# A change to a kernel

A Trainium2 kernel in raw Bass. Each change is traced through the code before it is run; then its result is given, and at the end why.

## The inputs

From the reference program:

~~~python
D_MODEL = 1024
BATCH = 1
SEQ = 512
DEPTH = 2
DEC_BATCH = 8
DEC_SEQ = 8
PAST_LEN = 1024
PAGE_SIZE = 128
MIX_WIDTH = D_MODEL
HEAD_DIM = 64
NSA_HEADS = 8
NSA_KV_HEADS = 2
NSA_GROUP = NSA_HEADS // NSA_KV_HEADS
NSA_WIDTH = NSA_HEADS * HEAD_DIM
KV_WIDTH = NSA_KV_HEADS * HEAD_DIM
CMP_STRIDE = 16
CMP_BLOCK = 2 * CMP_STRIDE
CMP_HIDDEN = 4 * HEAD_DIM
SLC_BLOCK = 64
SLC_TOP_N = 16
WINDOW = 512
SLC_QBLK = 64
WIN_QBLK = 128
FORCED_SCORE = 1.0e4
N_KV_SLOTS = 4
HG_WIDTH = MIX_WIDTH - NSA_WIDTH
HG_HEADS = 4
HG_DK = HG_WIDTH // HG_HEADS
HG_DV = HG_DK
HG_CHUNK = 32
D_FF = 4 * D_MODEL
ROPE_THETA = 10000.0
EPS = 1e-6
PROJ_SIZES = [NSA_WIDTH] + [KV_WIDTH] * 6 + [3 * NSA_HEADS] + [HG_WIDTH] * 4
IN_WIDTH = sum(PROJ_SIZES)
kernel_name = 'nsa_hgrn2_parallel_hybrid_step'
_drawn_inputs = setup_inputs
def setup_inputs(seed: int = 0) -> dict:
    key = jax.random.key(seed)
    ks = jax.random.split(key, 24)
    n_pages = PAST_LEN // PAGE_SIZE
    n_used = DEC_BATCH * n_pages
    n_pool = n_used + n_used // 4
    win_buf = min(WINDOW, PAST_LEN)
    def nrm(k, shape, scale):
        return scale * jax.random.normal(k, shape, jnp.float32)
    def gain(k, shape):
        return 1.0 + nrm(k, shape, 0.02)
    page_table = jax.random.permutation(ks[5], n_pool)[:n_used].reshape(DEC_BATCH, n_pages).astype(jnp.int32)
    return {
        'x_prompt': nrm(ks[0], (BATCH, SEQ, D_MODEL), 1.0),
        'x_sample': nrm(ks[1], (DEC_BATCH, DEC_SEQ, D_MODEL), 1.0),
        'cache_nsa_kv': nrm(ks[2], (DEPTH, n_pool, PAGE_SIZE, N_KV_SLOTS, NSA_KV_HEADS, HEAD_DIM), 1.0),
        'cache_win_kv': nrm(ks[3], (DEPTH, DEC_BATCH, win_buf, 2, NSA_KV_HEADS, HEAD_DIM), 1.0),
        'state_hgrn': nrm(ks[4], (DEPTH, DEC_BATCH, HG_HEADS, HG_DK, HG_DV), 0.5),
        'page_table': page_table,
        'attn_norm_g': gain(ks[6], (DEPTH, D_MODEL)),
        'w_in': nrm(ks[7], (DEPTH, D_MODEL, IN_WIDTH), D_MODEL ** -0.5),
        'q_norm_g': gain(ks[8], (DEPTH, HEAD_DIM)),
        'k_norm_g': gain(ks[9], (DEPTH, 3, HEAD_DIM)),
        'cmp_pos': nrm(ks[10], (DEPTH, 2, CMP_BLOCK, HEAD_DIM), 0.1),
        'cmp_w1': nrm(ks[11], (DEPTH, 2, CMP_BLOCK * HEAD_DIM, CMP_HIDDEN), (CMP_BLOCK * HEAD_DIM) ** -0.5),
        'cmp_b1': nrm(ks[12], (DEPTH, 2, CMP_HIDDEN), 0.01),
        'cmp_w2': nrm(ks[13], (DEPTH, 2, CMP_HIDDEN, HEAD_DIM), CMP_HIDDEN ** -0.5),
        'hg_lb_param': nrm(ks[14], (DEPTH, HG_WIDTH), 0.1),
        'hg_norm_g': gain(ks[15], (DEPTH, HG_DV)),
        'w_out': nrm(ks[16], (DEPTH, MIX_WIDTH, D_MODEL), MIX_WIDTH ** -0.5),
        'mlp_norm_g': gain(ks[17], (DEPTH, D_MODEL)),
        'w_up': nrm(ks[18], (DEPTH, D_MODEL, D_FF), D_MODEL ** -0.5),
        'w_down': nrm(ks[19], (DEPTH, D_FF, D_MODEL), D_FF ** -0.5),
    }
def setup_inputs(seed=0):
    import zlib
    import numpy as np
    out = dict(_drawn_inputs(seed))
    spreads = {}
    factors = {'q_norm_g': 8.0, 'k_norm_g': 3.837, 'cmp_b1': 8.0, 'hg_norm_g': 6.23, 'mlp_norm_g': 3.662}
    for name, (base, spread) in spreads.items():
        noise = np.random.default_rng([zlib.crc32(name.encode()), seed]).standard_normal(out[name].shape)
        drawn = base * np.exp(spread * noise) if base else spread * noise
        out[name] = jnp.asarray(drawn.astype(out[name].dtype))
    for name, factor in factors.items():
        out[name] = (out[name] * factor).astype(out[name].dtype)
    return out
~~~

## The kernel

This version passes the check below. Parts that the changes do not touch are left out, as marked.

~~~python
from contextlib import ExitStack
import numpy as np
import concourse.bass as bass
from concourse import mybir
F32 = mybir.dt.float32
F32R = mybir.dt.float32r
I32 = mybir.dt.int32
U32 = mybir.dt.uint32
ALU = mybir.AluOpType
ACT = mybir.ActivationFunctionType
AX = mybir.AxisListType.X
P = 128
DM = 1024
KC = DM // P
SEQ = 512
NB = 8
DT = 8
NS = NB * DT
# ... lines 19 to 23 left out
HD = 64
NH = 8
NKV = 2
NG = NH // NKV
PAST = 1024
# ... lines 29 to 31 left out
CH = 32
NCK = P // CH
WINB = 512
# ... lines 35 to 38 left out
NCP = SEQ // CST
# ... lines 40 to 49 left out
def _constants():
# ... lines 51 to 78 left out
    new = own & (np.arange(DT)[None, None, None] <= t[:, None, None, None])
# ... lines 80 to 93 left out
def build(nc, x_prompt, x_sample, cache_nsa_kv, cache_win_kv, state_hgrn, page_table,
# ... lines 95 to 98 left out
    with ExitStack() as ctx:
# ... lines 100 to 102 left out
        def sem(name):
            if name not in sems:
                if not free:
                    owned.append(ctx.enter_context(nc.semaphore(f"{name}_{len(owned)}")))
                    free.append(owned[-1])
                sems[name] = free.pop()
            return sems[name]
# ... lines 110 to 131 left out
        psum = ctx.enter_context(nc.psum_tensor("bank", [P, 8 * 512], F32))
        bank = [psum[:, i * 512:(i + 1) * 512] for i in range(8)]
# ... lines 134 to 140 left out
        def const(name, rows=P):
            o, w = CONST_W[name]
            return cst[0:rows, o:o + w]
        ident, ones, ones64 = const("ident"), const("ones"), const("ones64")
# ... lines 145 to 147 left out
        def bc(ap, n):
            return ap.unsqueeze(2).to_broadcast([ap.shape[0], ap.shape[1], n])
# ... lines 150 to 315 left out
        def feature_product(pe, out, S, i, w, cols, ah, al, n, operand=None):
# ... lines 317 to 326 left out
        def first_products(pe, banks, S, i, w, done, counts, operand=None):
# ... lines 328 to 384 left out
        def layer(l):
# ... lines 386 to 413 left out
            PB = 6
# ... lines 415 to 441 left out
            with nc.Block() as block:
# ... lines 443 to 509 left out
                def _(act):
# ... lines 511 to 534 left out
                    def keep_tokens(G, x):
# ... lines 536 to 541 left out
                        src = bank[2 + u % PB]
# ... lines 543 to 562 left out
                    def head_factors(x, n):
                        act.wait_ge(sem("qk_summed"), n)
                        step(act, act.activation(x, x, ACT.Ln, bias=eps, scale=1.0 / HD), "act_done")
                        act.activation(x, x, ACT.Exp, scale=-0.5).then_inc(sem("qk_rstd"), 1)
# ... lines 567 to 578 left out
                    def sigmoids(h):
# ... lines 580 to 584 left out
                        for t in (t0, t3, t6):
                            act.activation(t, t, ACT.Exp, scale=-1.0).then_inc(done, 1)
                        act.activation(t1, t1, ACT.Exp, scale=-1.0).then_inc(done, 1)
                        for i, t in enumerate((t0, t3, t6)):
                            act.wait_ge(done, n + i + 1)
                            act.activation(t, t, ACT.Ln, bias=one).then_inc(done, 1)
                        act.wait_ge(done, n + 5)
                        act.activation(t2, t0, ACT.Exp, scale=-1.0).then_inc(done, 1)
                    def forget(h):
# ... lines 594 to 597 left out
                        act.activation(t0, t0, ACT.Exp).then_inc(done, 1)
                        act.activation(t3, t3, ACT.Exp).then_inc(done, 1)
                        act.activation(hg[:, h, :], t6, ACT.Exp).then_inc(done, 1)
                        act.wait_ge(done, n + 9)
                        act.activation(t0, t0, ACT.Ln, bias=one).then_inc(done, 1)
                    def decays(h):
# ... lines 604 to 607 left out
                        act.activation(t0, t6, ACT.Exp).then_inc(done, 1)
                        act.activation(t2, t6, ACT.Exp, scale=-1.0).then_inc(done, 1)
                        act.activation(kd[:, h, :], kd[:, h, :], ACT.Exp).then_inc(done, 1)
                        act.activation(dec[:, h, :], dec[:, h, :], ACT.Exp).then_inc(done, 1)
# ... lines 612 to 634 left out
                def _(dve):
# ... lines 636 to 643 left out
                    dve.tensor_tensor(xs, XT[:, :, SEQ:N], bc(par[:, G_ATTN:G_ATTN + KC], NS), ALU.mult).then_inc(sem("xs_made"), 1)
# ... lines 645 to 698 left out
                    def sum_heads(i, x, r):
                        dve.wait_ge(sem("qk_squared"), i + 1)
                        dve.tensor_reduce(r, x.rearrange("p (h d) -> p h d", d=HD), AX, ALU.add).then_inc(sem("qk_summed"), 1)
# ... lines 702 to 749 left out
            QR = HT_[:, 0:TT * 512].rearrange("p (t c) -> p t c", t=TT)
# ... lines 751 to 754 left out
            with nc.Block() as block:
# ... lines 756 to 780 left out
                def _(pe):
# ... lines 782 to 793 left out
                    def updates(t):
# ... lines 795 to 797 left out
                        for h in range(HH):
                            for j in range(NCK):
                                rr = slice(j * CH, (j + 1) * CH)
# ... lines 801 to 803 left out
                    def sample_updates(s):
# ... lines 805 to 807 left out
                        for h in (2 * s, 2 * s + 1):
                            for g in range(2):
                                rr = slice(g * CH, (g + 1) * CH)
# ... lines 811 to 829 left out
                    def sample_outputs(s):
# ... lines 831 to 842 left out
                        for h in (2 * s, 2 * s + 1):
                            r0 = h % 2 * NS
                            ins = pe.matmul(bank[3][r0:r0 + NS, :], aTs[:, h], VmS[:, h], start=False, stop=True,
                                            skip_group_check=True)
# ... lines 847 to 887 left out
                def _(act):
                    def keep_kd(t):
# ... lines 890 to 892 left out
                        act.activation(kdt, bank[1].rearrange("p (h e) -> p h e", h=HH), ACT.Copy).then_inc(sem("hg_kd_kept"), 1)
# ... lines 894 to 928 left out
                def _(dve):
# ... lines 930 to 933 left out
                    def masked(t):
                        dve.wait_ge(sem("hg_scores"), t + 1)
                        if t >= 2:
                            dve.wait_ge(sem("hg_o_done"), t - 1)
                        dve.copy_predicated(aTm[t % 2], const("hgmask").bitcast(U32).unsqueeze(1).to_broadcast([P, HH, P]),
                                            bank[0].rearrange("p (h n) -> p h n", h=HH)).then_inc(sem("hg_masked"), 1)
# ... lines 940 to 982 left out
                    def finish(t):
                        dve.wait_ge(sem("hg_out_turned"), t + 1 + (t >= 2))
                        c = tokens_of(t)
                        dve.scalar_tensor_tensor(OT[:, HH:KC, c], bank[3].rearrange("p (h n) -> p h n", h=HH), col(G_HG),
                                                 hg[:, :, c], ALU.mult, ALU.mult).then_inc(sem("hg_finished"), 1)
# ... lines 988 to 1006 left out
                def _(pool):
                    clear_numbers(pool, over)
                    for h in range(HH):
                        pool.tensor_tensor(VmS[:, h], hi_tok[0:NS, NT, h * P:(h + 1) * P].unsqueeze(1).to_broadcast([NS, 4, P]),
                                           bc(const("batch", NS), P), ALU.mult).then_inc(sem("hg_apart"), 1)
# ... lines 1012 to 1017 left out
            QT = cut(NG * N).rearrange("p (g n) -> p g n", g=NG)
# ... lines 1019 to 1040 left out
            CU = [(k, p) for k in range(2) for p in range(4)]
            cut = cutter(R1)
            KCT = cut(NCALL)
            VC = cut(4 * P).rearrange("p (a c) -> p a c", a=4)
# ... lines 1045 to 1054 left out
            NP_ = NB // 2
# ... lines 1056 to 1060 left out
            QD = [QT[:, k, 0:SEQ].rearrange("p (b r) -> p b r", b=NB) for k in range(2)]
            sBD = QT[:, 2, 0:SEQ].rearrange("p (a c) -> p a c", a=NP_)
            ssT = QT[:, 3, 0:SEQ].rearrange("p (a r) -> p a r", a=NP_)
# ... lines 1064 to 1070 left out
            oA = cut(NP_ * HD).rearrange("p (a d) -> p a d", a=NP_)
            DMk = cut(NP_ * 16).rearrange("p (a j) -> p a j", a=NP_)
            gateR = cut(NP_ * 3).rearrange("p (a b) -> p a b", a=NP_)
            sm = cut(32)
            srs = cut(64)
# ... lines 1076 to 1115 left out
            with nc.Block() as block:
# ... lines 1117 to 1141 left out
                def _(pe):
                    for u, (k, t) in enumerate(TURNS):
# ... lines 1144 to 1146 left out
                        for g in range(n):
                            src = (q_tok, QR)[k][0:r, t, g * P:(g + 1) * P] if k < 2 else ktok[g][0:r, t, :]
# ... lines 1149 to 1161 left out
                    def turn_probs(n):
                        t, b, g = AU[n]
                        for v in range(NKV):
                            pe.wait_ge(sem("probs_scaled"), 2 * n + v + 1)
                            if n >= 1:
                                pe.wait_ge(sem(f"probsT_kept{v}"), n)
                            for j in range(t + 1):
                                ins = pe.transpose(bank[4 + v][:, j * P:(j + 1) * P],
                                                   probs[n % 4][:, v * 512 + j * P:v * 512 + (j + 1) * P], ident)
                            ins.then_inc(sem(f"probs_turned{v}"), 1)
                    def values(n):
# ... lines 1173 to 1178 left out
                        for j in range(t + 1):
                            for v in range(NKV):
                                ins = pe.matmul(bank[6 + i % 2][v * HD:(v + 1) * HD, g * P:(g + 1) * P],
# ... lines 1182 to 1184 left out
                                                skip_group_check=True)
# ... lines 1186 to 1193 left out
                def keep_turn(eng, u):
# ... lines 1195 to 1197 left out
                    src = bank[u % 4][:, 0:n * r].rearrange("p (g n) -> p g n", g=n)
# ... lines 1199 to 1203 left out
                def keep_probsT(eng, n, v):
# ... lines 1205 to 1208 left out
                    src, dst = bank[4 + v][:, 0:w], probsT[n % 2][:, v * 512:v * 512 + w]
# ... lines 1210 to 1212 left out
                def _(act):
                    act.activation(gate, win_tok[:, :, 256:WINW], ACT.Exp, scale=-1.0).then_inc(sem("gate_exp"), 1)
                    for u in range(0, len(TURNS), 2):
                        keep_turn(nc.scalar, u)
                    for n in range(NA + LAG + 2):
                        if LAG <= n < NA + LAG:
                            keep_probsT(nc.scalar, n - LAG, 0)
                        if n < NA:
# ... lines 1221 to 1227 left out
                            for v in range(NKV):
                                act.activation(probs[n % 4][:, v * 512:v * 512 + w], bank[2 * (n % 2) + v][:, 0:w], ACT.Exp,
                                               bias=nmax[:, 2 * n + v:2 * n + v + 1],
                                               accum_out=rsum[:, 2 * n + v:2 * n + v + 1]).then_inc(sem("probs_made"), 1)
                        m = n - LAG - 2
                        if m >= 0 and m % (2 * NG) == 2 * NG - 1:
                            t = AU[m][0]
                            act.wait_ge(sem("valued"), m + 1)
                            act.activation(OTN[:, :, t * P:(t + 1) * P], bank[6 + (NT - 1 - t) % 2].rearrange(
                                "p (g q) -> p g q", g=NG), ACT.Copy).then_inc(sem("o_kept"), 1)
# ... lines 1238 to 1299 left out
            def outputs(pe, w):
# ... lines 1301 to 1309 left out
                pe.wait_ge(sem("gelu_done"), w + 1)
# ... lines 1311 to 1328 left out
            def gelu_x(act, w):
# ... lines 1330 to 1336 left out
                for t, f in ((cu, ACT.Square), (cx, ACT.Identity)):
                    for h in range(2):
                        ins = act.activation(hidden_of(w, t)[:, h], hidden_heads(w, h), f,
                                             bias=par[:, P_HB + 2 * k + h:P_HB + 2 * k + h + 1])
# ... lines 1341 to 1353 left out
            def gelu_product(dve, w):
# ... lines 1355 to 1357 left out
                dve.tensor_tensor(c, x, c, ALU.mult).then_inc(sem("gelu_done"), 1)
            def keep_values(dve, w):
# ... lines 1360 to 1362 left out
                if p == 0:
                    for g in range(NG):
                        rr = slice(g * NCP, (g + 1) * NCP)
# ... lines 1366 to 1378 left out
            with nc.Block() as block:
# ... lines 1380 to 1427 left out
                def _(pe):
# ... lines 1429 to 1437 left out
                    def hidden(g):
# ... lines 1439 to 1445 left out
                        for jj in range(2):
                            c = q + 4 * jj
                            for s in range(2):
                                o = jj * n + s
                                xh, xl = FTH[g % NQ][:, o:o + n], FTL[g % NQ][:, o:o + n]
                                first, last = q == 0 and jj == 0 and s == 0, q == 3 and jj == 1 and s == 1
                                for h in range(2):
                                    out, cols = hidden_bank(w, h), slice(h * P, (h + 1) * P)
                                    pe.matmul(out, W1H[:, s, c, cols], xh, start=first and (h == 0 or CU[w][1] == 0), stop=False,
                                              skip_group_check=True)
# ... lines 1456 to 1492 left out
                    def sample_turn():
                        pe.wait_ge(sem("s_probs"), 1)
                        pe.matmul(bank[6][:, 0:NP_ * NCS], const("groupsum"), sp_, start=True, stop=True).then_inc(sem("s_imp"), 1)
# ... lines 1496 to 1535 left out
                def split_weights_hi(act, k, q):
# ... lines 1537 to 1540 left out
                    act.activation(W1H[:, :, c], W1R[:, :, c], ACT.Copy).then_inc(sem("w1_hi"), 1)
                @block.scalar
                def _(act):
# ... lines 1544 to 1550 left out
                    def keep_keys(w):
                        act.wait_ge(sem("c_out_done"), w + 1)
                        act.activation(KCT[:, w * P:(w + 1) * P], bank[7][:, 0:P], ACT.Copy)
                        n = P
                        if w == 0:
                            n = P + NCP
                            act.activation(KCT[:, NCC:NCALL], bank[7][:, P:n], ACT.Copy)
                        if w:
                            act.wait_ge(sem("kc_normed"), w)
                        act.activation(ksq[:, 0:n], bank[7][:, 0:n], ACT.Square).then_inc(sem("kc_squared"), 1)
                    def key_factors(w):
# ... lines 1562 to 1564 left out
                        act.activation(ksq[:, 0:n], ksq[:, 0:n], ACT.Exp, scale=-0.5).then_inc(sem("kc_rstd"), 1)
# ... lines 1566 to 1571 left out
                    def exponentials(t):
                        act.wait_ge(sem("c_shifted"), t + 1)
                        act.activation(cs[t], cs[t], ACT.Exp).then_inc(sem("c_exp"), 1)
                    def keep_prompt_turn(i):
# ... lines 1576 to 1578 left out
                        act.activation(csT[i], bank[6][:, :], ACT.Copy).then_inc(sem("c_turn_kept"), 1)
                    for g in range(NCQ):
# ... lines 1581 to 1599 left out
                        if g == 25:
                            act.wait_ge(sem("s_shifted"), 1)
                            act.activation(sp3[:, :, 0:NC], sp3[:, :, 0:NC], ACT.Exp).then_inc(sem("s_exp"), 1)
# ... lines 1603 to 1606 left out
                def _(dve):
# ... lines 1608 to 1618 left out
                    def keep_bias(w):
# ... lines 1620 to 1622 left out
                        dve.tensor_tensor(par[:, P_HB + 2 * k:P_HB + 2 * k + 2], x, par[:, P_B1 + 2 * k:P_B1 + 2 * k + 2],
                                          ALU.add).then_inc(sem("bias_kept"), 1)
# ... lines 1625 to 1642 left out
                    def spread_queries():
                        for k, y in enumerate((QN, QT)):
                            for v in range(NKV):
                                rr = slice(v * HD, (v + 1) * HD)
# ... lines 1647 to 1656 left out
                    def shift(t):
# ... lines 1658 to 1664 left out
                        dve.tensor_tensor(p3, p3, bc(cm[t][:, 0:8], NCP), ALU.add).then_inc(sem("c_shifted"), 1)
                    def probabilities(t):
# ... lines 1667 to 1671 left out
                        step(dve, dve.tensor_reduce(m[:, 8:16], p3, AX, ALU.add), "dve_done")
# ... lines 1673 to 1676 left out
                        dve.tensor_tensor(p3, p3, bc(m[:, 16:24], NCP), ALU.mult).then_inc(sem("c_probs"), 1)
                    def add_branch(t):
                        dve.wait_ge(sem("c_valued"), t + 1)
                        o = OTN[:, :, t * P:(t + 1) * P]
                        dve.tensor_tensor(o, o, value_bank(t).rearrange("p (g q) -> p g q", g=NG), ALU.add).then_inc(sem("c_kept"), 1)
                    def mask_gates():
                        dve.wait_ge(sem("w1_v_lo"), 4)
                        dve.memset(sp3[:, :, NC:NCS], 0.0)
                        dve.tensor_tensor(gm, gate[0:NS, NT, :].unsqueeze(1).to_broadcast([NS, NP_, 24]),
                                          bc(const("pair", NS), 24), ALU.mult).then_inc(sem("gate_masked"), 1)
                    def sample_shift():
                        dve.wait_ge(sem("s_scored"), 1)
                        sc = bank[6][:, 0:NP_ * NCS].rearrange("p (a c) -> p a c", a=NP_)[:, :, 0:NC]
                        step(dve, dve.tensor_reduce(sm[:, 0:4], sc, AX, ALU.max, negate=True), "dve_done")
                        dve.tensor_tensor(sp3[:, :, 0:NC], sc, bc(sm[:, 0:4], NC), ALU.add).then_inc(sem("s_shifted"), 1)
                        step(dve, dve.tensor_tensor(gx, bank[6][:, NP_ * NCS:NP_ * (NCS + 24)].rearrange(
                            "p (a h b) -> p a h b", a=NP_, h=NH), const("head").unsqueeze(1).unsqueeze(3).to_broadcast([P, NP_, NH, 3]),
                            ALU.mult), "dve_done")
                        dve.tensor_reduce(gateR, gx.rearrange("p a h b -> p a b h"), AX, ALU.add)
                    def sample_probs():
                        pr = sp3[:, :, 0:NC]
                        dve.wait_ge(sem("s_exp"), 1)
                        step(dve, dve.tensor_reduce(sm[:, 4:8], pr, AX, ALU.add), "dve_done")
                        step(dve, dve.reciprocal(sm[:, 8:12], sm[:, 4:8]), "dve_done")
                        step(dve, dve.tensor_tensor(pr, pr, bc(sm[:, 8:12], NC), ALU.mult), "s_probs")
                        for q in range(2):
                            rr = slice(q * NS, (q + 1) * NS)
                            ins = dve.tensor_copy(sBD[rr, :, q * NCS:(q + 1) * NCS], sp3[rr])
                        ins.then_inc(sem("s_apart"), 1)
                    def least_blocks():
                        dve.wait_ge(sem("s_imp"), 1)
                        step(dve, dve.tensor_reduce(imp, bank[6][:, 0:NP_ * NCS].rearrange("p (a j c) -> p a j c", a=NP_, c=4),
                                                    AX, ALU.add), "imp_made")
                        it, vt = imp[:, :, 1:15], val[:, :, 1:15]
                        ix = const("blkidx")[:, 1:15].unsqueeze(1).to_broadcast([P, NP_, 14])
                        step(dve, dve.tensor_reduce(sm[:, 12:16], it, AX, ALU.min), "dve_done")
                        step(dve, dve.tensor_tensor(vt, it, bc(sm[:, 12:16], 14), ALU.is_le), "dve_done")
                        step(dve, dve.tensor_tensor(vt, vt, ix, ALU.mult), "dve_done")
                        step(dve, dve.tensor_reduce(sm[:, 16:20], vt, AX, ALU.max), "dve_done")
                        step(dve, dve.tensor_tensor(vt, ix, bc(sm[:, 16:20], 14), ALU.is_equal), "dve_done")
                        dve.tensor_scalar(DMk[:, :, 1:15], vt, NEG, None, ALU.mult)
                    for g in range(NCQ):
                        if g == 2:
                            split_weights_lo(3)
                        for i, e in enumerate(entries(g) if g else ()):
# ... lines 1722 to 1725 left out
                        if q == 0 and w >= 0:
                            if CU[w][1] == 0:
# ... lines 1728 to 1731 left out
                        if q == 0 and w >= 1 and CU[w - 1][0] == 0:
                            norm_keys(w - 1)
                        if q == 3 and w >= 0 and CU[w][0] == 1:
# ... lines 1735 to 1759 left out
            KTS = smp_scope.enter_context(nc.sbuf_tensor(f"KTS_{l}", [P, 3072], F32, side="right"))
            slots += [((R2, 0), (R2, 1024), (R2, 2048)), ((R1, 0), (R1, 1024), (R1, 2048)),
                      ((HT_, 3072), (R2, 3072 + 14 * P), (R1, R_HI))]
            assert len(slots) == max(PLACE) + 1
            kTb = [KTS[:, i * 1536:(i + 1) * 1536] for i in range(2)]
            cut = cutter(R1, R_ATT)
            Sb = [cut(1664) for _ in range(2)]
            cut = cutter(R2, 3072)
            PT = cut(14 * P).rearrange("p (j r) -> p j r", j=14)
            NSLC = PAST + NS
            KEY_BANKS = (1, 6, 7, 0)
            def load_out_granule(sp, dst, g, landed):
                cols = slice(g * GW, (g + 1) * GW)
                for v in range(NKV):
                    sp.dma_start(dst[v * HD:(v + 1) * HD, 0:NG, :], w_out[l, v * NG * HD:(v + 1) * NG * HD, cols].rearrange(
# ... lines 1775 to 1780 stand in the diff
                def _(sp):
                    load_past(sp, 4)
                    sp.wait_ge(sem("s_valued"), 1)
                    load_past(sp, 5)
                    load_past(sp, 6)
                    sp.wait_ge(sem("b_valued"), 1)
                    load_past(sp, 7)
                    for g in range(2):
                        load_out_granule(sp, RAW[:, g * KC * GWX:g * KC * GWX + KC * GW].rearrange("p (c n) -> p c n", c=KC), g,
                                         sem(f"m_w_raw{g}"))
                @block.gpsimd
                def _(pool):
                    pool.wait_ge(sem("out_hi"), 1)
                    pool.tensor_tensor(w0_part(1), W0, w0_part(0).bitcast(F32), ALU.subtract)
                @block.tensor
                def _(pe):
                    def turn_keys(a):
# ... lines 1798 to 1824 stand in the diff
                                ins = pe.matmul(bank[5][q * NS:(q + 1) * NS, i * NS:(i + 1) * NS], QD[1][:, 2 * a + q, :],
                                                KT[:, i, SEQ:N], start=True, stop=True)
                        ins.then_inc(sem("b_scored"), 1)
# ... lines 1828 to 1844 stand in the diff
                            pe.wait_ge(sem("o_ready"), a)
                        pe.wait_ge(sem("pT_kept"), 4 * a + 4)
                        for i, (js, new) in enumerate(((range(8), 12), (range(8, 12), 13))):
                            for j in (*js, new):
                                for q in range(2):
                                    for v in range(NKV):
                                        rr = slice(q * NS + 32 * v, q * NS + 32 * v + 32)
                                        if j == new:
                                            p, x = PT[0:NS, j, rr], vtok[i][0:NS, NT, v * HD:(v + 1) * HD]
                                        else:
                                            p, x = PT[:, j, rr], past_row(2 * a + q, j)[:, P + v * HD:P + (v + 1) * HD]
                                        ins = pe.matmul(bank[0][rr, i * HD:(i + 1) * HD], p, x, start=(j == js[0]), stop=(j == new),
                                                        skip_group_check=True)
                        ins.then_inc(sem("b_valued"), 1)
                    turn_keys(0)
                    scores(0)
# ... lines 1861 to 1876 stand in the diff
                        ins = pe.transpose(bank[0][0:HD, a * P:(a + 1) * P], oA[:, a, :], ident)
# ... lines 1878 to 1907 stand in the diff
                            act.wait_ge(sem("m_w_raw0"), 16 * 3)
# ... lines 1909 to 1935 stand in the diff
                        step(dve, dve.tensor_tensor(c, c, gateR[:, a, 1:3], ALU.mult), "dve_done")
                        dve.wait_ge(sem("b_valued"), a + 1)
                        step(dve, dve.scalar_tensor_tensor(oA[:, a, :], bank[0][:, 0:HD], c[:, 0:1], oA[:, a, :], ALU.mult, ALU.add),
                             "dve_done")
# ... lines 1940 to 1963 stand in the diff
                                        bank[0][0:HD, :].rearrange("p (n v g t) -> p v g n t", n=NB, v=NKV, g=NG)[:, v])
            smp_scope.close()
            mix_scope.close()
            mlp_scope = ExitStack()
            S7 = Split(mlp_scope, "m_", l, [sem(f"m_w_raw{i}") for i in range(2)],
                       lambda i: i // 2 + 1 + 2 * min(i // 2 + 1, 2), 1)
            UH, UL = (mlp_scope.enter_context(nc.sbuf_tensor(n, [P, KC * N], F32R))[:, :].rearrange("p (c n) -> p c n", c=KC)
                      for n in (f"UH_{l}", f"UL_{l}"))
            sq2_ = mlp_scope.enter_context(nc.sbuf_tensor(f"sq2_{l}", [P, 4 * N], F32))
            sq2 = [sq2_[:, i * N:(i + 1) * N] for i in range(2)]
            relu = [sq2_[:, 2 * N + i * HALF:2 * N + (i + 1) * HALF] for i in range(4)]
            last = l + 1 == DEPTH
# ... lines 1976 to 1982 left out
            U7 = [(kind, q, 2 * g + m, s, i) for i, (kind, q, g) in enumerate(G7) for m in range(2) for s in range(2)]
# ... lines 1984 to 1987 left out
            with nc.Block() as block:
                @block.sync
                def _(sp):
                    for i, (kind, q, g) in enumerate(G7):
                        cols = slice(g * GW, (g + 1) * GW)
# ... lines 1993 to 1998 left out
                        if kind == "up":
                            src = w_up[bass.ds(l, 1)].rearrange("o (c p) n -> p (o c) n", p=P)[
                                :, :, q * FQ + g * GW:q * FQ + (g + 1) * GW]
                        else:
                            src = w_down[bass.ds(l, 1)].rearrange("o (c p) n -> p (o c) n", p=P)[:, KC * q:KC * (q + 1), cols]
                        load_granule(sp, S7, i, src)
# ... lines 2005 to 2017 left out
                def _(pool):
                    for i in range(1, len(G7)):
                        split_lo(pool, S7, i, GW)
                    if l + 1 < DEPTH:
                        first_lo(pool, slice(0, KC))
                @block.tensor
                def _(pe):
                    def turn_prompt(c):
# ... lines 2026 to 2028 left out
                        for t in range(NT):
                            ins = pe.transpose(bank[c % 2][:, t * P:(t + 1) * P], XT[:, c, t * P:(t + 1) * P], ident)
                        ins.then_inc(sem("y_turned"), 1)
                    def turn_samples(c):
                        b = bank[2 + (len(U7) + c // 4) % 6]
                        return pe.transpose(b[0:NS, c % 4 * P:(c % 4 + 1) * P], XT[:, c, SEQ:N], ident)
                    first_products(pe, bank[2:6], S7, 0, GW, "mix_lo", lambda c: c + 1, (UH, UL))
                    for u, (kind, q, m, s, i) in enumerate(U7):
# ... lines 2037 to 2046 left out
                        first = kind == "down" and m == 0 and s == 0
# ... lines 2048 to 2051 left out
                        feature_product(pe, bank[2 + u % 6][:, 0:HALF], S7, i, GW, slice(m % 2 * P, (m % 2 + 1) * P), ah, al,
                                        halves(s), ("relu_lo", 16 * q + 2) if first else None).then_inc(sem("m_done"), 1)
# ... lines 2054 to 2061 left out
                def relu_hi(act, n):
# ... lines 2063 to 2066 left out
                    act.activation(UH[:, n % 16 // 2, halves(n % 2)], relu[n % 4], ACT.Copy).then_inc(sem("relu_hi"), 1)
                @block.scalar
                def _(act):
# ... lines 2070 to 2073 left out
                    for c in range(KC):
                        act.activation(UH[:, c, :], OT[:, c, :], ACT.Copy).then_inc(sem("mix_hi"), 1)
                    split_hi(act, S7, 1, GW, 0)
                    for u, (kind, q, m, s, i) in enumerate(U7):
# ... lines 2078 to 2082 left out
                        if u == NOUT + 4:
                            norm_logs(act, "n2")
                            act.activation(rstd[:, :], rstd[:, :], ACT.Exp, scale=-1.0).then_inc(sem("n2_rstd"), 1)
# ... lines 2086 to 2105 left out
                def _(dve):
# ... lines 2107 to 2114 left out
                    for u, (kind, q, m, s, i) in enumerate(U7):
# ... lines 2116 to 2126 left out
                        else:
                            dve.wait_ge(sem("m_done"), u + 1)
                            x = XT[:, m, halves(s)]
                            if kind == "out":
                                dve.tensor_tensor(x, x, bank[2 + u % 6][:, 0:HALF], ALU.add).then_inc(sem("m_added"), 1)
# ... lines 2132 to 2135 left out
                            else:
# ... lines 2137 to 2142 left out
                                dve.tensor_tensor(x, x, grown[n % 2], ALU.add).then_inc(sem("m_grown"), 1)
# ... lines 2144 to 2174 left out
~~~

## The check

Each version is built for the chip and then run in the instruction-level simulator with its race detector on. The run must end, and the outputs must be finite and agree with the reference within bounds. A version can fail by a data race, a semaphore race, a deadlock, NaN or inf, wrong values, a read of memory that it has not written, or a refusal by the build. The simulator fills memory that was never written with NaN and refuses most reads of bytes that still belong to an earlier tile.

## Change 1, to the kernel above

~~~diff
--- before.py
+++ after.py
@@ -1775,6 +1775,8 @@
                         "(g d) n -> d g n", d=HD)).then_inc(landed, 16)
                 sp.dma_start(dst[:, NG:KC, :], w_out[l, NH * HD:DM, cols].rearrange("(c p) n -> p c n", p=P)
                              ).then_inc(landed, 16)
+            def probs_bank(i):
+                return bank[0 if i % 2 else 7]
             PARTS = [j * P for j in range(8)] + [NSLC + j * P for j in range(4)]
             with nc.Block() as block:
                 @block.sync
@@ -1798,27 +1800,27 @@
                         for n in range(6):
                             q, i = n // 3, n % 3
                             b = 2 * a + q
-                            u = 6 * a + n
                             if i == 0:
                                 pe.wait_ge(sem(f"past_loaded{PLACE[b]}"), past_count(b))
                             if n >= 4:
-                                pe.wait_ge(sem("k_kept"), u - 6 if a else u - 3)
+                                pe.wait_ge(sem("k_kept"), 3 * a + n - 3)
                             if n == 3 and a >= 2:
                                 pe.wait_ge(sem("o_ready"), a - 1)
                             for j in range(4):
                                 ins = pe.transpose(bank[KEY_BANKS[n % 4]][:, j * P:(j + 1) * P], rows_at(b, i)[:, j, 0:P], ident)
                             ins.then_inc(sem("k_turned"), 1)
                     def scores(a):
-                        pe.wait_ge(sem("k_kept"), 6 * a + 3)
+                        pe.wait_ge(sem("k_kept"), 3 * a + 3)
+                        pe.wait_ge(sem("k_kept_dve"), 3 * a + 3)
                         if a == 0:
-                            pe.wait_ge(sem("first_k_kept"), 3)
                             pe.wait_ge(sem("cx_kept"), len(CU))
                         for i in range(3):
                             if a >= 1 and i != 1:
                                 pe.wait_ge(sem("b_read"), 2 * a - 1 if i == 0 else 2 * a)
                             for q in range(2):
-                                pe.matmul(bank[2 + i][q * NS:(q + 1) * NS, :], QD[1][:, 2 * a + q, :],
-                                          kTb[q][:, i * 512:(i + 1) * 512], start=True, stop=True)
+                                ins = pe.matmul(bank[2 + i][q * NS:(q + 1) * NS, :], QD[1][:, 2 * a + q, :],
+                                                kTb[q][:, i * 512:(i + 1) * 512], start=True, stop=True)
+                        ins.then_inc(sem("b_past_scored"), 1)
                     def new_scores(a):
                         for q in range(2):
                             for i in range(2):
@@ -1828,17 +1830,23 @@
                     def turn_probs(a):
                         s = Sb[a % 2]
                         for i in range(4):
-                            u = 4 * a + i
                             pe.wait_ge(sem("b_probs"), 2 * a + (1 if i < 2 else 2))
-                            if u >= 2:
-                                pe.wait_ge(sem("pT_kept"), u - 1)
+                            if i >= 2:
+                                pe.wait_ge(sem("pT_kept"), 4 * a + i - 1)
+                            elif a + 1 == NP_:
+                                pe.wait_ge(sem("o_ready"), a)
+                            elif i == 0:
+                                pe.wait_ge(sem("k_kept"), 3 * a + 6)
+                            else:
+                                pe.wait_ge(sem("k_kept_dve"), 3 * a + 4)
+                            out = probs_bank(i)
                             if i < 3:
                                 for j in range(4):
                                     o = PARTS[4 * i + j]
-                                    ins = pe.transpose(bank[6 + i % 2][:, j * P:(j + 1) * P], s[:, o:o + P], ident)
+                                    ins = pe.transpose(out[:, j * P:(j + 1) * P], s[:, o:o + P], ident)
                             else:
                                 for j, o in enumerate((PAST, NSLC + WINB)):
-                                    ins = pe.transpose(bank[7][0:NS, j * P:(j + 1) * P], s[:, o:o + NS], ident)
+                                    ins = pe.transpose(out[0:NS, j * P:(j + 1) * P], s[:, o:o + NS], ident)
                             ins.then_inc(sem("p_turned"), 1)
                     def values(a):
                         if a >= 1:
@@ -1861,16 +1869,20 @@
                     outputs(pe, len(CU) - 1)
                     pe.wait_ge(sem("vc_kept"), NP_)
                     for a in range(NP_):
-                        ins = pe.matmul(bank[5][:, a * P:(a + 1) * P], ssT[:, a, :], VC[:, a, :], start=True, stop=True)
+                        for q in range(2):
+                            for v in range(NKV):
+                                rr = slice(q * NS + 32 * v, q * NS + 32 * v + 32)
+                                ins = pe.matmul(bank[5][rr, P + a * HD:P + (a + 1) * HD], ssT[:, a, rr],
+                                                VC[:, a, v * HD:(v + 1) * HD], start=True, stop=True, skip_group_check=True)
                     ins.then_inc(sem("s_valued"), 1)
-                    pe.wait_ge(sem("oa_made"), 1)
                     new_scores(0)
                     for a in range(NP_):
                         if a + 1 < NP_:
                             turn_keys(a + 1)
+                        turn_probs(a)
+                        if a + 1 < NP_:
                             scores(a + 1)
                             new_scores(a + 1)
-                        turn_probs(a)
                         values(a)
                     pe.wait_ge(sem("o_ready"), NP_)
                     for a in range(NP_):
@@ -1878,30 +1890,33 @@
                     ins.then_inc(sem("s_o_turned"), 1)
                 @block.scalar
                 def _(act):
-                    def keep_keys(a, first=0, end=6):
-                        for n in range(first, end):
-                            u = 6 * a + n
-                            act.wait_ge(sem("k_turned"), u + 1)
-                            if a >= 1:
-                                act.wait_ge(sem("b_scored"), a)
-                            act.activation(kTb[n // 3][:, n % 3 * 512:(n % 3 + 1) * 512], bank[KEY_BANKS[n % 4]][:, :], ACT.Copy
+                    def keep_keys(a):
+                        if a >= 1:
+                            act.wait_ge(sem("b_scored"), a)
+                        for n in range(3):
+                            act.wait_ge(sem("k_turned"), 6 * a + n + 1)
+                            act.activation(kTb[0][:, n * 512:(n + 1) * 512], bank[KEY_BANKS[n]][:, :], ACT.Copy
                                            ).then_inc(sem("k_kept"), 1)
+                    def exponentials(a, i):
+                        lo, hi = ((0, NSLC), (NSLC, 1664))[i]
+                        act.wait_ge(sem("b_maxed"), 2 * a + i + 1)
+                        act.activation(Sb[a % 2][:, lo:hi], Sb[a % 2][:, lo:hi], ACT.Exp, bias=srs[:, 2 * a + i:2 * a + i + 1],
+                                       accum_out=srs[:, 8 + 2 * a + i:9 + 2 * a + i]).then_inc(sem("b_probs"), 1)
                     gelu_x(act, len(CU) - 1)
-                    keep_keys(0, 0, 2)
+                    keep_keys(0)
                     gelu_sigmoid(act, len(CU) - 1)
-                    keep_keys(0, 2, 3)
                     for a in range(NP_):
-                        if a + 1 < NP_:
+                        if a == 0:
+                            keep_keys(1)
+                        exponentials(a, 0)
+                        if 1 <= a < NP_ - 1:
                             keep_keys(a + 1)
-                        for i, (lo, hi) in enumerate(((0, NSLC), (NSLC, 1664))):
-                            act.wait_ge(sem("b_maxed"), 2 * a + i + 1)
-                            act.activation(Sb[a % 2][:, lo:hi], Sb[a % 2][:, lo:hi], ACT.Exp, bias=srs[:, 2 * a + i:2 * a + i + 1],
-                                           accum_out=srs[:, 8 + 2 * a + i:9 + 2 * a + i]).then_inc(sem("b_probs"), 1)
+                        exponentials(a, 1)
                         if a >= 1:
                             act.wait_ge(sem("b_valued"), a)
                         for i in range(4):
                             act.wait_ge(sem("p_turned"), 4 * a + i + 1)
-                            src = bank[6 + i % 2][:, :].rearrange("p (j r) -> p j r", j=4)
+                            src = probs_bank(i).rearrange("p (j r) -> p j r", j=4)
                             src, dst = (src, PT[:, 4 * i:4 * i + 4]) if i < 3 else (src[0:NS, 0:2], PT[0:NS, 12:14])
                             act.activation(dst, src, ACT.Copy).then_inc(sem("pT_kept"), 1)
                         if a == 2:
@@ -1909,27 +1924,43 @@
                             act.activation(w0_part(0), W0, ACT.Copy).then_inc(sem("out_hi"), 1)
                 @block.vector
                 def _(dve):
-                    def masked(a):
+                    def keep_keys(a):
+                        if a >= 1:
+                            dve.wait_ge(sem("b_scored"), a)
+                        for n in range(3, 6):
+                            dve.wait_ge(sem("k_turned"), 6 * a + n + 1)
+                            dve.tensor_copy(kTb[1][:, n % 3 * 512:(n % 3 + 1) * 512], bank[KEY_BANKS[n % 4]][:, :]
+                                            ).then_inc(sem("k_kept_dve"), 1)
+                    def new_masked(a):
+                        return const("newneg")[:, a * NS:(a + 1) * NS]
+                    def masked_past(a):
                         s = Sb[a % 2]
-                        new = const("newneg")[:, a * NS:(a + 1) * NS]
-                        dve.wait_ge(sem("b_scored"), a + 1)
+                        dve.wait_ge(sem("b_past_scored"), a + 1)
                         if a >= 2:
                             dve.wait_ge(sem("p_turned"), 4 * (a - 1))
                         for i in range(2):
                             dve.tensor_tensor(s[:, i * 512:(i + 1) * 512].rearrange("p (j c) -> p j c", c=64),
                                               bank[2 + i][:, :].rearrange("p (j c) -> p j c", c=64),
                                               bc(DMk[:, a, 8 * i:8 * i + 8], 64), ALU.add)
-                        dve.tensor_tensor(s[:, PAST:NSLC], bank[5][:, 0:NS], new, ALU.add).then_inc(sem("b_read"), 1)
+                    def masked_new(a):
+                        s = Sb[a % 2]
+                        dve.wait_ge(sem("b_scored"), a + 1)
+                        dve.tensor_tensor(s[:, PAST:NSLC], bank[5][:, 0:NS], new_masked(a), ALU.add).then_inc(sem("b_read"), 1)
                         dve.wait_ge(sem("b_read"), 2 * a + 1)
                         dve.tensor_reduce(srs[:, 2 * a:2 * a + 1], s[:, 0:NSLC], AX, ALU.max, negate=True
                                           ).then_inc(sem("b_maxed"), 1)
+                    def masked_window(a):
+                        s = Sb[a % 2]
                         dve.tensor_tensor(s[:, NSLC:NSLC + DT], bank[4][:, 0:DT], const("winneg"), ALU.add)
                         dve.tensor_copy(s[:, NSLC + DT:NSLC + WINB], bank[4][:, DT:WINB])
-                        dve.tensor_tensor(s[:, NSLC + WINB:1664], bank[5][:, NS:2 * NS], new, ALU.add).then_inc(sem("b_read"), 1)
+                        dve.tensor_tensor(s[:, NSLC + WINB:1664], bank[5][:, NS:2 * NS], new_masked(a), ALU.add
+                                          ).then_inc(sem("b_read"), 1)
                         dve.wait_ge(sem("b_read"), 2 * a + 2)
                         dve.tensor_reduce(srs[:, 2 * a + 1:2 * a + 2], s[:, NSLC:1664], AX, ALU.max, negate=True
                                           ).then_inc(sem("b_maxed"), 1)
                     def finish(a):
+                        if a == 0:
+                            dve.wait_ge(sem("oa_made"), 1)
                         dve.wait_ge(sem("b_probs"), 2 * a + 2)
                         c = srs[:, 16 + 2 * a:18 + 2 * a]
                         step(dve, dve.reciprocal(c, srs[:, 8 + 2 * a:10 + 2 * a]), "dve_done")
@@ -1940,24 +1971,24 @@
                         dve.scalar_tensor_tensor(oA[:, a, :], bank[0][:, HD:2 * HD], c[:, 1:2], oA[:, a, :], ALU.mult, ALU.add
                                                  ).then_inc(sem("o_ready"), 1)
                     gelu_argument(dve, len(CU) - 1)
-                    for n in range(3, 6):
-                        dve.wait_ge(sem("k_turned"), n + 1)
-                        dve.tensor_copy(kTb[1][:, n % 3 * 512:(n % 3 + 1) * 512], bank[KEY_BANKS[n % 4]][:, :]
-                                        ).then_inc(sem("first_k_kept"), 1)
+                    keep_keys(0)
                     gelu_product(dve, len(CU) - 1)
+                    dve.wait_ge(sem("gelu_done"), len(CU))
+                    masked_past(0)
                     keep_values(dve, len(CU) - 1)
                     dve.wait_ge(sem("s_valued"), 1)
-                    for q in range(2):
-                        for v in range(NKV):
-                            rr = slice(q * NS + 32 * v, q * NS + 32 * v + 32)
-                            ins = dve.tensor_tensor(oA[rr], bank[5][rr, :].rearrange("p (a c) -> p a c", a=NP_)[
-                                :, :, v * HD:(v + 1) * HD], bc(gateR[rr, :, 0], HD), ALU.mult)
-                    ins.then_inc(sem("oa_made"), 1)
-                    for a in range(NP_ + 1):
-                        if a < NP_:
-                            masked(a)
-                        if a >= 1:
-                            finish(a - 1)
+                    dve.tensor_tensor(oA, bank[5][:, P:P + NP_ * HD].rearrange("p (a d) -> p a d", a=NP_), bc(gateR[:, :, 0], HD),
+                                      ALU.mult).then_inc(sem("oa_made"), 1)
+                    masked_new(0)
+                    masked_window(0)
+                    for a in range(NP_):
+                        if a + 1 < NP_:
+                            keep_keys(a + 1)
+                            masked_past(a + 1)
+                            masked_new(a + 1)
+                        finish(a)
+                        if a + 1 < NP_:
+                            masked_window(a + 1)
                     dve.wait_ge(sem("s_o_turned"), 1)
                     for v in range(NKV):
                         dve.tensor_copy(OTN[v * HD:(v + 1) * HD, :, SEQ:N].rearrange("p g (n t) -> p g n t", n=NB),
~~~

### Trace

1. Hunks in order.
- H1 adds `probs_bank(i)`: bank 0 for odd i, bank 7 for even i.
- H2 recounts the `k_kept` waits for three ACT copies per a, replaces `first_k_kept` with `k_kept_dve`, and adds `b_past_scored`.
- H3 moves the turned probabilities from banks 6/7 to 7/0 with new waits.
- H4 writes the compressed values of bank 5 into columns from P, per 32-row quadrant. It drops `pe.wait_ge(sem("oa_made"), 1)` and puts `turn_probs(a)` before `scores(a + 1)`.
- H5 gives ACT kTb[0] and splits the exponentials.
- H6 gives DVE kTb[1] and splits `masked` into past, new and window. `finish(0)` waits for `oa_made`.
- H7 reorders DVE and makes oA with one instruction.

2. Key banks, `turn_keys(A)`. n = 0..5 uses banks 1, 6, 7, 0, 1, 6.
- n=4 overwrites n=0 and waits `k_kept` 3A+1. n=5 waits 3A+2. Each a adds three, so for A=0 these are 1 and 2, for A=2 they are 7 and 8, and for A=3 they are 10 and 11. Each names exactly the copy of n=0 or n=1.
- n=0 and n=1 overwrite the previous n=4 and n=5, copied by DVE. `scores(A-1)` waited `k_kept_dve` 3A, earlier on PE.
- n=2 takes bank 7, last read by pT copy i=2 of A-2. `values(A-2)` waited `pT_kept` 4(A-2)+4.
- n=3 takes bank 0, last read by finish(A-2), whose `o_ready` count is A-1; that is the printed wait.
The key banks are closed.

3. Probability banks, `turn_probs(a)`.
- i=0 overwrites bank 7, holding key n=2 of a+1. `k_kept` 3a+6 is that copy.
- i=1 overwrites bank 0, holding key n=3 of a+1. `k_kept_dve` 3a+4 is the first DVE copy of a+1.
- i=2 and i=3 wait `pT_kept` 4a+1 and 4a+2, the copies of i=0 and i=1.
- a=3 has no further keys. `o_ready` 3 is finish(2), the reader of bank 0; bank 7 was emptied before `values(2)`.
- `values(a)` writes bank 0 after `pT_kept` 4a+4.
All counts match their readers.

4. kTb reuse. Both `keep_keys(a)` wait `b_scored` a, which follows scores(a-1) on PE. TensorE matmuls complete in order, so those operand reads are finished. `scores(a)` waits both key semaphores at 3a+3.

5. Can the new order hang?
- Start: ACT copies n=0..2 before `gelu_sigmoid`. k_turned 3 needs only loads and the unchanged start of PE. DVE's n=3..5 follow `gelu_argument` and need k_kept 1 and 2. No cycle appears.
- a=0: ACT keep_keys(1) needs b_scored 1 and k_turned 7..9; PE turn_keys(1) n=4 needs k_kept 4. DVE reaches masked_new(0) and masked_window(0), giving b_maxed 1 and 2. Then both exponentials run, then turn_probs(0), scores(1) with b_read 1 and 2, new_scores(1), values(0). DVE masked_past(1) gets b_past_scored 2, and finish(0) gets b_valued 1.
- a=1: ACT exp(1,0) needs b_maxed 3, issued before finish(0). keep_keys(2) needs k_turned 13..15, which do not need n=3. n=3 needs o_ready 1 from finish(0), whose values(0) are already issued. exp(1,1) needs b_maxed 4, from masked_window(1) after finish(0). turn_probs(1) then proceeds.
- a=3: turn_probs needs b_probs 7 and 8 and o_ready 3. DVE in trip 2 runs finish(2), then masked_window(3), after values(2). The loop ends.
No deadlock.

6. Score reads. DVE increments `b_read` as new(0)=1, window(0)=2, new(1)=3, window(1)=4. scores(1) waits 1 before banks 2 and 3 and 2 before bank 4; new_scores(1) follows. VectorE is FIFO, and b_read 1 comes after masked_past(0). Sb reuse at a=2 waits `p_turned` 4, the end of turn_probs(0). PT reuse waits `b_valued` a. These hold.

7. Arithmetic of H4. Each matmul has lhsT ssT [128,32], rhs VC [128,64] and out [32,64], at columns 128+64a, ending at 384 within 512. The old full product read at row group (q,v) and columns v*64 is the same number. `start=True` clears bits for the quadrant, not data, and every product is one group of one matmul, so the values survive. The single DVE read shape [128,4,64] matches oA, and bc(gateR[:, :, 0], HD) gives [128,4,64]. It has one PSUM tensor input and is legal.

8. Does anything replace the dropped `oa_made` wait? PE now issues:
`ins.then_inc(sem("s_valued"), 1)` then `new_scores(0)`.
That function, fully printed, has no wait and writes `bank[5][q * NS:(q + 1) * NS, i * NS:(i + 1) * NS]`, rows 0-127 and columns 0-127. DVE does `dve.wait_ge(sem("s_valued"), 1)` and reads `bank[5][:, P:P + NP_ * HD]`, rows 0-127 and columns 128-383. The byte ranges are disjoint, so no value is overwritten.
The Trainium skill's PSUM page states that a TensorE write and a VectorE read on one bank and quadrant collide even at disjoint columns, and that ordering must go by bank × quadrant. All four quadrants are shared here.

9. Is there an indirect order? DVE's next wait on PE is `b_scored` 1 in masked_new(0), after the read. PE's next wait on DVE that implies the read is b_read 1 in scores(1), after new_scores(0). `oa_made` is now waited only by DVE itself in finish(0). Neither direction is ordered. Both sides start from the same event: DVE stands at `s_valued`, because PE needed `vc_kept` from keep_values just before it, and PE continues with four short products. Overlap is therefore plausible in time too.

10. masked_past(0) writes Sb[0], cut from R1 at R_ATT, after `gelu_done` 8 but before PE's `outputs(pe, len(CU) - 1)` is known to have finished. Whether the gelu product lies under Sb is in left-out lines; it is not guessed at. The old order had `s_valued` in between.

11. oA. finish(0) waits `oa_made` before its first accumulation, and later finishes follow it. srs columns reach 16+8=24 of 64. `load_past` 5 and 6 still follow `s_valued`, and 7 follows `b_valued` 1.

12. Weighing. Counts, shapes, deadlock and values hold. What remains is the unordered bank 5 pair, PE new_scores(0) against the DVE read for oA, sharing bank and quadrants. It is an order-free pair on every schedule by bank, though not by byte. The possible Sb alias would be of the same class. The forecast is a conflict report at bank 5; if only bytes are compared, the version should pass.

Verdict before the run: it fails with a data race (chance of passing: 38 in 100).

### Result

The version failed with a data race.

~~~text
PsumBankConflict: PSUM bank conflict (core 0): DVE READ(bank) and the earlier PE WRITE(bank) both use PSUM bank 5, partitions 0-31, and nothing orders them: the earlier instruction is PE instruction #2811 and engine DVE is only synchronized with PE instructions through #2809.
Prior Instruction I-7639 :  PE Matmult out=[dt.float32@bank_set+2624:[[4096, 64], [1, 64]]] in=[dt.float32@R1_0_set+14776:[[18392, 128], [1, 64]], dt.float32@R1_0_set+11960:[[18392, 128], [1, 64]]] start_tensor_calc=True stop_tensor_calc=True tile_size=(128, 64) tile_position=(0, 0) 
Current Instruction I-8210 : DVE TensorTensor wait:S[s_valued_94]>=1 out=[dt.float32@HT_0_set+4096:[[4608, 128], [1, 256]]] in=[dt.float32@bank_set+2688:[[4096, 128], [1, 256]], dt.float32@HT_0_set+4416:[[4608, 128], [3, 4], [0, 64]]] op=AluOpType.mult  update:S[oa_made_113]++1
~~~

## Trying a fix

Steps 8 and 9 found it. PE #2811, I-7639, is the `new_scores(0)` product at bank 5, column 64. DVE's I-8210 reads columns 128-383 there, ordered only through #2809 by `s_valued`. H4 dropped PE's `oa_made` wait; the repair restores it before `new_scores(0)`.

~~~diff
--- before.py
+++ after.py
@@ -1876,4 +1876,5 @@
                                                 VC[:, a, v * HD:(v + 1) * HD], start=True, stop=True, skip_group_check=True)
                     ins.then_inc(sem("s_valued"), 1)
+                    pe.wait_ge(sem("oa_made"), 1)
                     new_scores(0)
                     for a in range(NP_):
~~~

The wait puts all four `new_scores(0)` products after the DVE read of bank 5. DVE reaches `oa_made` needing only `b_past_scored` 1, the value copies and `s_valued`, all issued earlier on PE, so no cycle forms. Later bank 5 writes wait for `b_read`. The remaining risk is the earlier `masked_past(0)`, whose Sb[0] may share bytes with operands of the last `outputs` in left-out lines; that would show as a further race. Chance of passing: 84 in 100.

The patched version passed the check.

The run confirms that the order restored before `new_scores(0)` is enough for the check; it was not run on a chip. The patch cures the fault. PE issues in order, so the wait holds back the four products and also what PE issues after them, `turn_keys(1)` first, until the oA read is done. The forecast's "needing only" and "all issued earlier on PE" are false: the value copies are DVE's own, and DVE also waits for `gelu_done`, which it increments itself, and for `k_turned` in `keep_keys(0)`. The doubt about Sb[0] brought no report.

## Why change 1 failed

The rule is the one on the Trainium skill's PSUM page: TensorE and VectorE are kept apart by bank and quadrant, so disjoint columns do not help. The passing kernel read bank 5 too, but `pe.wait_ge(sem("oa_made"), 1)` held `new_scores(0)` behind that read. On a chip, if the accesses overlap in time, the page gives error 1004 and wrong read data. That overlap is plausible, but it was not run on a chip.

The trace in hindsight. The forecast before the change was run was right, and steps 8 and 9 decided it: the dropped wait, the shared quadrants, the missing order. Step 9 has one false detail: "PE's next wait on DVE that implies the read is b_read 1 in scores(1)". `turn_probs(0)` comes earlier. Its `b_probs` 1 follows `b_maxed` 1, and its `k_kept_dve` 4 comes from DVE directly, both after the read. All are still after `new_scores(0)`.

Step 2 says bank 7 was "last read by pT copy i=2 of A-2"; for A=1 there is no such copy, so that trip stayed unexamined. The same holds for bank 0: for A=1 there is no finish(A-2), and the printed `o_ready` wait applies only from a=2 on, so "The key banks are closed" claimed more than the step had shown.

Step 12's doubt about bytes is settled: between TensorE and VectorE in PSUM the checker works by bank and quadrant. Step 10 rested on left-out lines. The patched version keeps `masked_past(0)` there and passed, so the checker found no race in it.

To carry over. When a change drops or moves a wait between two of TensorE, VectorE and ScalarE, list the accesses of both to each PSUM bank and quadrant that they share, reads and writes alike and whatever their columns. For each pair, find the wait or chain of waits that still orders it.
